# A change to a kernel

A Trainium2 kernel in Tile for eight cores. Each change is traced through the code before it is run; then its result is given, and at the end why.

## The inputs

From the reference program:

~~~python
D_MODEL = 1024
BATCH = 1
SEQ = 1024
DEPTH = 4
N_MIXERS = 3
BLOCK_Q = 128
EPS = 1e-6
GLA_HEADS = 4
GLA_KEY_DIM = D_MODEL // 2
GLA_VAL_DIM = D_MODEL
GLA_DK = GLA_KEY_DIM // GLA_HEADS
GLA_DV = GLA_VAL_DIM // GLA_HEADS
GLA_GATE_RANK = 16
GLA_GATE_NORMALIZER = 16.0
GLA_CHUNK = 64
GLA_IN = 2 * GLA_KEY_DIM + 2 * GLA_VAL_DIM + GLA_GATE_RANK
MLA_HEADS = 16
MLA_Q_RANK = 256
MLA_KV_RANK = 128
MLA_NOPE = 128
MLA_ROPE = 64
MLA_V = 128
MLA_WIDTH = MLA_HEADS * MLA_V
MLA_IN = MLA_Q_RANK + MLA_KV_RANK + MLA_ROPE + MLA_WIDTH
ROPE_THETA = 10000.0
SB_HEADS = 16
SB_HEAD_DIM = 64
SB_WIDTH = SB_HEADS * SB_HEAD_DIM
SB_IN = 4 * SB_WIDTH
N_GLA_LAYERS = (DEPTH + 2) // 3
N_MLA_LAYERS = (DEPTH + 1) // 3
N_SB_LAYERS = DEPTH // 3
kernel_name = "interleaved_gla_mla_stickbreaking_trunk"
_drawn_inputs = setup_float32
def setup_float32(seed: int = 0) -> dict:
    key = jax.random.key(0)
    ks = jax.random.split(key, 20)
    def w(k, shape, fan_in):
        return jax.random.normal(k, shape, jnp.float32) * (fan_in ** -0.5)
    def gain(k, shape):
        return 1.0 + 0.01 * jax.random.normal(k, shape, jnp.float32)
    nA, nB, nC = N_GLA_LAYERS, N_MLA_LAYERS, N_SB_LAYERS
    return {
        "x": jax.random.normal(ks[0], (BATCH, SEQ, D_MODEL), jnp.float32),
        "norm_g": gain(ks[1], (DEPTH, D_MODEL)),
        "final_g": gain(ks[2], (D_MODEL,)),
        "gla_w_in": w(ks[3], (nA, D_MODEL, GLA_IN), D_MODEL),
        "gla_w_gate2": w(ks[4], (nA, GLA_GATE_RANK, GLA_KEY_DIM), GLA_GATE_RANK),
        "gla_b_gate": 0.1 * jax.random.normal(ks[5], (nA, GLA_KEY_DIM), jnp.float32),
        "gla_norm_g": gain(ks[6], (nA, GLA_DV)),
        "gla_w_out": w(ks[7], (nA, GLA_VAL_DIM, D_MODEL), GLA_VAL_DIM),
        "mla_w_in": w(ks[8], (nB, D_MODEL, MLA_IN), D_MODEL),
        "mla_q_norm_g": gain(ks[9], (nB, MLA_Q_RANK)),
        "mla_kv_norm_g": gain(ks[10], (nB, MLA_KV_RANK)),
        "mla_w_uq": w(ks[11], (nB, MLA_Q_RANK, MLA_HEADS * (MLA_NOPE + MLA_ROPE)), MLA_Q_RANK),
        "mla_w_ukv": w(ks[12], (nB, MLA_KV_RANK, MLA_HEADS * (MLA_NOPE + MLA_V)), MLA_KV_RANK),
        "mla_w_out": w(ks[13], (nB, MLA_WIDTH, D_MODEL), MLA_WIDTH),
        "sb_w_in": w(ks[14], (nC, D_MODEL, SB_IN), D_MODEL),
        "sb_w_out": w(ks[15], (nC, SB_WIDTH, D_MODEL), SB_WIDTH),
    }
def setup_float32(seed=0):
    import zlib
    import numpy as np
    out = dict(_drawn_inputs(seed))
    spreads = {}
    factors = {'norm_g': 2.99,
     'final_g': 5.568,
     'gla_norm_g': 6.571,
     'mla_q_norm_g': 8.0,
     'mla_kv_norm_g': 8.0}
    for name, (base, spread) in spreads.items():
        noise = np.random.default_rng([zlib.crc32(name.encode()), seed]).standard_normal(out[name].shape)
        drawn = base * np.exp(spread * noise) if base else spread * noise
        out[name] = __import__('jax').numpy.asarray(drawn.astype(out[name].dtype))
    for name, factor in factors.items():
        out[name] = (out[name] * factor).astype(out[name].dtype)
    return out
def setup_inputs():
    return {k: jnp.asarray(v).astype(jnp.bfloat16) for k, v in setup_float32(0).items()}
~~~

## The kernel

This version passes the check below. Parts that the changes do not touch are left out, as marked.

~~~python
import contextlib
import numpy as np
import ml_dtypes
import concourse.bass as bass
from concourse import mybir
from concourse.libnrt import PhysicalAddress, get_dma_mask_from_physical
from concourse.replica_groups import logical_to_physical_core_id
DT = mybir.dt.bfloat16
H = mybir.dt.float16
F32 = mybir.dt.float32
AF = mybir.ActivationFunctionType
ALU = mybir.AluOpType
AX = mybir.AxisListType
G8 = [list(range(8))]
MESH = ("core_a", "core_b", "hbm")
EPS = 1e-6
NEG = -1e30
class Op:
    def __init__(self, fn, durs, deps=(), acq=None, prio=0, delay=0.0, after=0.0, pen=0.0, kind=128):
        self.fn, self.durs, self.deps = fn, durs, list(deps)
        self.acq = (acq, 1) if isinstance(acq, str) else acq
        self.prio, self.delay, self.after, self.pen, self.kind = prio, delay, after, pen, kind
        self.frees, self.end, self.eng = [], None, None
def run_ops(ops, slots):
# ... lines 25 to 27 left out
    todo = list(ops)
# ... lines 29 to 31 left out
    while todo:
# ... lines 33 to 52 left out
        _, op, eng, t, dur, taken = best
# ... lines 54 to 97 left out
def kernel(tc, ins, outs):
    nc = tc.nc
    with (
        tc.sbuf_pool(name="wts", bufs=1) as wp,
        tc.sbuf_pool(name="act", bufs=1) as ap,
        tc.sbuf_pool(name="work", bufs=2) as kp,
    ):
        ET = mybir.EngineType
        with tc.manual_schedule(engines={ET.PE, ET.Activation, ET.DVE, ET.Pool}):
            _build(tc, nc, ins, outs[0], wp, ap, kp)
def _build(tc, nc, ins, out, wp, ap, kp):
# ... lines 109 to 116 left out
    def banks(n1, n2, ns=0):
        with tc.psum_pool(name="ps", bufs=1, reuse_waits="tile") as pp:
            cur.pp, cur.n1, cur.n2, cur.ns = pp, n1, n2, ns
            yield
    def b1(shape, dt=F32):
        return cur.pp.tile(shape, dt, name="b1", tag="b1", bufs=cur.n1)
    def bs(shape, dt=F32):
        return cur.pp.tile(shape, dt, name="bs", tag="bs", bufs=cur.ns)
    def b2(shape, dt=F32):
        return cur.pp.tile(shape, dt, name="b2", tag="b2", bufs=cur.n2)
    x = ap.tile([128, 1024], F32, name="x")
    g0row = wp.tile([128, 1024], DT, name="gain", tag="gain", bufs=2)
# ... lines 129 to 134 left out
    wide = kp.tile([128, 512], H, name="s2_3", tag="s2_3", bufs=1)
# ... lines 136 to 139 left out
    xb = kp.tile([128, 1024], DT, name="xb", tag="h", bufs=1)
    nc.sync.dma_start(out=xb[:], in_=ins["x"][0])
    cst = wp.tile([128, 1160], DT, name="cst")
    cst16 = wp.tile([128, 512], H, name="cst16")
    ident, _, m1, cm, mla_neg, sb_neg, ntri, nones, mend = (cst[:, 128 * i:128 * i + 128] for i in range(9))
    m2 = cst[:, 1152:1160]
    ident16, hident, xident, oident = (cst16[:, 128 * i:128 * i + 128] for i in range(4))
    SPL = [(0, 512), (512, 256), (768, 256)]
    inflight = []
    cfg = K()
    cfg.depth = 4
    cfg.behind = None
    def wload(out, in_):
        i = nc.sync.dma_start(out=out, in_=in_)
        if cfg.behind is not None:
            tc.add_manual_dep(i.ins, cfg.behind.ins.name,
                              mybir.DependencyInfo(mybir.DependencyClass.Sync, mybir.DependencyReason.DATA),
                              reason="loads behind an exchange")
            cfg.behind = None
        if len(inflight) >= cfg.depth:
            tc.add_manual_dep(i.ins, inflight[-cfg.depth].ins.name,
                              mybir.DependencyInfo(mybir.DependencyClass.Sync, mybir.DependencyReason.DATA),
                              reason="bounded loads in flight")
        if inflight:
            tc.add_manual_dep(i.ins, inflight[-1].ins.name,
                              mybir.DependencyInfo(mybir.DependencyClass.NoSync, mybir.DependencyReason.SCHED_ONLY),
                              reason="loads in order")
        inflight.append(i)
        return i
    def bcast_row(src, n, name):
        t = wp.tile([128, n], DT, name=name)
        nc.sync.dma_start(out=t[:], in_=src.to_broadcast([128, n]))
        return t
    gB = [None] * 5
    def load_gain(i):
        src = ins["norm_g"][i:i + 1, :] if i < 4 else ins["final_g"][:].unsqueeze(0)
        t = wp.tile([128, 1024], DT, name="gain", tag="gain", bufs=2)
        (nc.sync.dma_start if i == 0 else wload)(out=t[:], in_=src.to_broadcast([128, 1024]))
        gB[i] = t
    def s2(i, shape, dt=DT):
# ... lines 180 to 194 stand in the diff
            nc.sync.dma_start(out=w.g2[16:17], in_=ins["gla_b_gate"][j:j + 1, :])
        w.part = [None] * 4
        for i, lo, n in ((1, 512, 512), (2, 1024, 1024), (0, 0, 512), (3, 2048, 1024)):
            t = wp.tile([128, 8, n], DT, name=f"gla_w{i}", tag=f"gla_w{i}")
            m = 1024 if i == 2 else 512
            st = 1024 // m
            for c in range(0, n, m):
                for k in range(0, 8, st):
                    wload(out=t[:, k:k + st, c:c + m], in_=win[:, k:k + st, lo + c:lo + c + m])
                    if i == 2 and k == 3 and j == 0:
                        wload(out=cst[:, 256:512], in_=d_pack[:, 256:512])
                    if i == 1 and k == 2:
                        small()
                        if j == 0:
                            nc.sync.dma_start(out=cst[:, 1024:1160], in_=d_pack[:, 1024:1160])
            w.part[i] = t
# ... lines 211 to 217 stand in the diff
        if j == 0:
            for o, n in SPL:
                st = 1024 // n
                for k in range(0, 8, st):
                    wload(out=w.out[:, k:k + st, o:o + n], in_=wo[:, k:k + st, o:o + n])
        else:
            for k in range(8):
                wload(out=w.out[:, k], in_=wo[:, k])
    def load_mla():
        w = K()
        win = ins["mla_w_in"][0].rearrange("(k p) n -> p k n", p=128)
        w.lat = wp.tile([128, 8, 512], DT, name="mla_lat", tag="mla_lat")
        for k in range(0, 8, 2):
            wload(out=w.lat[:, k:k + 2, 0:448], in_=win[:, k:k + 2, 0:448])
        w.uq = wp.tile([128, 2, 384], DT, name="mla_uq")
        wload(out=w.uq[:], in_=ins["mla_w_uq"][0].rearrange("(k p) n -> p k n", p=128))
        w.ukv = wp.tile([128, 512], DT, name="mla_ukv")
        nc.sync.dma_start(out=w.ukv[:], in_=ins["mla_w_ukv"][0])
        w.gq = bcast_row(ins["mla_q_norm_g"][0:1, :], 256, "gq")
        w.gkv = bcast_row(ins["mla_kv_norm_g"][0:1, :], 128, "gkv")
        w.tok = wp.tile([128, 128], H, name="tabtok")
        nc.sync.dma_start(out=w.tok[:], in_=d_tok[bass.ds(pid * 128, 128), :])
        wload(out=cst[:, 0:128], in_=d_pack[:, 0:128])
        wload(out=cst[:, 512:1024], in_=d_pack[:, 512:1024])
        w.tab = wp.tile([128, 2048], H, name="tabt")
        wload(out=w.tab[:], in_=d_tabt[:, :])
        w.g = [wp.tile([128, 8, 1024], DT, name=f"mla_g{i}", tag=f"slotC{i}") for i in range(2)]
        mla_gate(w, 0, 0)
        return w
    def mla_gate(w, i, c):
        win = ins["mla_w_in"][0].rearrange("(k p) n -> p k n", p=128)
        if True:
            for k in range(0, 8, 2):
                wload(out=w.g[i][:, k:k + 2, c:c + 512],
                      in_=win[:, k:k + 2, 448 + 1024 * i + c:960 + 1024 * i + c])
    def load_mla_rest(w):
# ... lines 254 to 258 left out
        wo = ins["mla_w_out"][0].rearrange("(k p) n -> p k n", p=128)
        for i in range(8):
            t = wp.tile([128, 2, 1024], DT, name=f"mla_out{i}", tag=f"slotD{i}")
            for k in range(2):
                wload(out=t[:, k], in_=wo[:, 2 * i + k])
            w.out.append(t)
    def mla_swaps(w):
        nc.gpsimd.tensor_copy(w.lat[:, :, 448:480], w.lat[:, :, 416:448])
        nc.gpsimd.tensor_copy(w.lat[:, :, 480:512], w.lat[:, :, 384:416])
        w.qr = wp.tile([128, 2, 128], DT, name="mla_qr")
        w.qs = wp.tile([128, 2, 128], DT, name="mla_qs")
# ... lines 270 to 274 left out
    sbw = ins["sb_w_in"][0].rearrange("(k p) n -> p k n", p=128)
    def load_sb_qkv(w):
# ... lines 277 to 280 left out
        w.k = wp.tile([128, 8, 1024], DT, name="sb_k", tag="gla_w2")
        cols(w.k, 1024, 1024)
        w.q = wp.tile([128, 8, 1024], DT, name="sb_q", tag="gla_w3")
        cols(w.q, 0, 1024)
        w.v = []
        for i in range(2):
            w.v.append(wp.tile([128, 8, 512], DT, name=f"sb_v{i}", tag=f"gla_w{i}"))
            cols(w.v[i], 2048 + 512 * i, 512)
    def load_sb_g(w):
        w.g = wp.tile([128, 8, 1024], DT, name="sb_g", tag="slotC0")
        for k in range(8):
            wload(out=w.g[:, k], in_=sbw[:, k, 3072:4096])
    def load_sb_out(w):
        w.out = wp.tile([128, 8, 1024], DT, name="sb_out", tag="slotB")
        wo = ins["sb_w_out"][0].rearrange("(k p) n -> p k n", p=128)
# ... lines 296 to 305 left out
    def rstd_of(ssq, n, width, eps=EPS):
        ms = kp.tile([128, n], F32, name="ms", tag="ms", bufs=4)
        nc.vector.tensor_scalar(ms[:], ssq, 1.0 / width, eps, op0=ALU.mult, op1=ALU.add)
        r = kp.tile([128, n], F32, name="rstd", tag="rstd", bufs=4)
        nc.gpsimd.tensor_tensor(out=r[:], in0=ms[:], in1=nhalf[:, 0:n], op=ALU.pow)
        return r
    def warm(n):
        p = b1([128, 512])
        for i in range(n):
            nc.tensor.matmul(p[:], ident16, cst16[:], start=i == 0, stop=i == n - 1)
    class Norm:
        def __init__(self, gb, slot=None):
            self.gb = gb
            self.ssq = kp.tile([128, 3], F32, name="ssq", tag="ssq")
            self.xg = kp.tile([128, 1024], H, name="xg", tag="xg", bufs=1)
            self.junk = kp.tile([128, 512], DT, name="junk", tag="junk", bufs=1)
            self.part = kp.tile([128, 1], F32, name="part", tag="part")
            if slot is not None:
                self.raw = s2(slot, [128, 8, 128], H)
        def piece(self, i, add, gain=None):
            o, n = SPL[i]
            sl = slice(o, o + n)
            if gain is None:
                gain = self.gb[:, sl]
            if add is not None:
                nc.vector.tensor_tensor(out=x[:, sl], in0=x[:, sl], in1=add, op=ALU.add)
                src = x[:, sl]
            else:
                src = xb[:, sl]
            nc.scalar.activation(self.junk[:, 0:n], src, AF.Square, scale=1.0 / 512, accum_out=self.ssq[:, i:i + 1])
            nc.vector.scalar_tensor_tensor(out=self.xg[:, sl], in0=src, scalar=0.0625, in1=gain,
                                           op0=ALU.mult, op1=ALU.mult)
# ... lines 338 to 340 left out
        def tr(self, i):
            o, n = SPL[i]
            c, m = o // 128, n // 128
            pt = b1([128, m, 128], H)
            for k in range(m):
                nc.tensor.transpose(pt[:, k], self.xg[:, 128 * (c + k):128 * (c + k) + 128], ident16)
            if i == 0:
                nc.scalar.copy(self.raw[:, c:c + m], pt[:])
            else:
                nc.vector.tensor_copy(self.raw[:, c:c + m], pt[:])
        def pieces(self, adds, gains=(None,) * 3):
            if adds[0] is None:
                for i in range(3):
                    self.piece(i, None, gains[i])
# ... lines 355 to 358 left out
            self.piece(0, adds[0], gains[0])
            self.piece(1, adds[1], gains[1])
            if self.raw is not None:
                self.tr(0)
            self.piece(2, adds[2], gains[2])
# ... lines 364 to 367 left out
        def rstd(self):
            self.ms = kp.tile([128, 1], F32, name="ms", tag="ms", bufs=4)
            nc.vector.tensor_tensor(out=self.ms[:], in0=self.ssq[:, 2:3], in1=self.part[:], op=ALU.add)
            self.r = kp.tile([128, 1], F32, name="nrstd", tag="nrstd")
            nc.gpsimd.tensor_tensor(out=self.r[:], in0=self.ms[:], in1=nhalf[:, 0:1], op=ALU.pow)
        def last(self):
            self.tr(2)
            self.dg = kp.tile([128, 128], H, name="ndg", tag="dg", bufs=4)
            nc.vector.tensor_scalar(self.dg[:], ident16, self.r[:], None, op0=ALU.mult)
        def rows(self):
            p = b1([128, 128])
            nc.tensor.matmul(p[:], ones[:], self.dg[:], start=True, stop=True)
            rB = self.rB = ap.tile([128, 128], F32, name="rB", tag="rB")
            nc.scalar.copy(rB[:], p[:])
        def norm_T(self, *engs):
            rB = self.rB
            hT = kp.tile([128, 8, 128], H, name="hT", tag="hT")
            for c, eng in zip((0, 4), engs):
                eng.tensor_tensor(out=hT[:, c:c + 4], in0=self.raw[:, c:c + 4],
                                        in1=rB[:].unsqueeze(1).to_broadcast([128, 4, 128]), op=ALU.mult)
            return hT
    def transpose_to(dst, src, n):
        for c in range(0, n, 4):
            m = min(4, n - c)
            pt = b1([128, m, 128], H)
            for i in range(m):
                nc.tensor.transpose(pt[:, i], src[:, 128 * (c + i):128 * (c + i) + 128], ident16)
            if c % 8 == 0:
                nc.vector.tensor_copy(dst[:, c:c + m], pt[:])
            else:
                nc.scalar.copy(dst[:, c:c + m], pt[:])
    def out_proj(lhs, w, groups, gb, slot, gains=(None,) * 3):
        po = [b1([128, 512]) for _ in range(3)]
        last = groups[-1][-1]
        first = groups[0][0]
        nm = Norm(gb, slot)
        for ks in groups:
            for i, (o, n) in enumerate(SPL):
                for k in ks:
                    nc.tensor.matmul(po[i][:, 0:n], lhs(k), w(k)[:, o:o + n], start=k == first, stop=k == last)
        nm.pieces([po[i][:, 0:n] for i, (o, n) in enumerate(SPL)], gains)
        return nm
    def gla(nm, w, gb, first, slot, hook):
        early = 4
# ... lines 412 to 417 stand in the diff
        rcv = s2(7, [128, 8, 65], F32)
        sin = s2(9, [128, 8, 128], H)
        coll = tc.collective(replica_groups=G8, shared_outs=[rcv[:], sin[:]], sems=2)
        cc = coll.__enter__()
        raw = nm.raw
        pk = b1([128, 512])
        def kmm(ks):
            for k in ks:
                nc.tensor.matmul(pk[:], raw[:, k], w.part[1][:, k], start=k == 0, stop=k == 7)
        nm.last()
        if not first:
# ... lines 429 to 434 stand in the diff
        if not first:
            nm.rows()
        nc.vector.tensor_tensor(out=alT[0:16], in0=pa[:], in1=nm.rB[0:16], op=ALU.mult)
        hT = nm.norm_T(nc.gpsimd, nc.vector if first else nc.gpsimd)
        pv = {}
        v = s2(3, [128, 1024], H)
        def vmm(o, n, ks, evac=True):
            if o not in pv:
                pv[o] = b1([128, n])
            for k in ks:
                nc.tensor.matmul(pv[o][:], raw[:, k], w.part[2][:, k, o:o + n], start=k == 0, stop=k == 7)
            if ks[-1] == 7 and evac:
                nc.scalar.activation(v[:, o:o + n], pv[o][:], AF.Copy, scale=nm.r[:])
        def vall(ks):
            for k in ks:
                for o, n in SPL:
                    vmm(o, n, [k], False)
        if first:
            kmm(range(0, 3))
        else:
            vmm(0, 512, range(0, 3))
        pz = b1([128, 512])
        nc.tensor.matmul(pz[:], alT[:], w.g2[:], start=True, stop=True)
        sp = s2(10, [128, 512], H)
# ... lines 459 to 464 stand in the diff
            for h in hs:
                for k in range(8):
                    nc.tensor.matmul(p[:, h], w.part[i][:, k, 128 * h:128 * h + 128], hT[:, k],
                                     start=k == 0, stop=k == 7)
        def pc_mm():
            pc = b1([128, 4, 128])
            for h in range(4):
                nc.tensor.matmul(pc[:, h], sp[:, 128 * h:128 * h + 128], m1, start=True, stop=True)
            return pc
        def em_ep(pc):
            cq = s2(0, [128, 4, 128], F32)
            em = s2(17 if first else 1, [128, 4, 128], F32)
            ep = s2(2, [128, 4, 128], F32)
            nc.vector.tensor_scalar(cq[:], pc[:], 42.0, -42.0, op0=ALU.min, op1=ALU.max)
            nc.scalar.activation(em[:], cq[:], AF.Exp, scale=-1.0)
            nc.scalar.activation(ep[:], cq[:], AF.Exp)
            return em, ep
        pd = b1([128, 512])
        nc.tensor.matmul(pd[:], mend, sp[:], start=True, stop=True)
        paux = b1([128, 4, 8])
        for h in range(4):
# ... lines 486 to 491 stand in the diff
        nc.scalar.activation(eaux[:], paux[:], AF.Exp)
        kdec = s2(11, [128, 512], H)
# ... lines 494 to 500 stand in the diff
        sndb, rcvb = snd.bitcast(H), rcv.bitcast(H)
        nc.vector.tensor_copy(
            snd[:, :, 64:65].rearrange("p (h e) o -> p h e o", e=2),
            eaux[:, :, 6:7].unsqueeze(2).to_broadcast([128, 4, 2, 1]))
        if first:
            for h in range(4):
                o = 256 * h
                src = pv[0][:, o:o + 256] if h < 2 else pv[o][:]
                if h < 2:
                    nc.scalar.activation(v[:, o:o + 256], src, AF.Copy, scale=nm.r[:])
                else:
                    nc.vector.tensor_scalar(v[:, o:o + 256], src, nm.r[:], None, op0=ALU.mult)
            parts = ((0, 1, nc.scalar.copy), (2, 1, nc.vector.tensor_copy), (1, 1, nc.scalar.copy),
                     (3, 1, nc.vector.tensor_copy))
        else:
            vmm(512, 256, range(8))
            vmm(768, 256, range(8))
            parts = ((0, 2, nc.vector.tensor_copy), (2, 1, nc.vector.tensor_copy), (3, 1, nc.scalar.copy))
        if first:
            pkT = b1([128, 4, 128])
            proj_T(pkT, 1, range(1))
        for h0, m, copy in parts:
            p = b1([128, m, 256])
            for h in range(h0, h0 + m):
                nc.tensor.matmul(p[:, h - h0], kdec[:, 128 * h:128 * h + 128], v[:, 256 * h:256 * h + 256],
                                 start=True, stop=True)
            copy(sndb[:, 2 * h0:2 * h0 + 2 * m, 0:128], p[:].rearrange("p h (e c) -> p (h e) c", e=2))
        if not first:
            pc = pc_mm()
        n = cc.remote_dma_broadcast_einops(rcv[:], snd[:], remote_sem=cc.sems[0], rearrange="R p S c -> S p R c")
        cc.wait_inc(cc.sems[0], n, acquire=[rcv[:]])
        if not first:
            em, ep = em_ep(pc)
        if not first:
# ... lines 535 to 541 left out
        nc.vector.tensor_tensor(out=kf[:], in0=pkT[:], in1=em[:], op=ALU.mult)
# ... lines 543 to 547 left out
        nc.gpsimd.tensor_tensor(out=kx[:, 0], in0=kf[:, :, 0:64],
                                in1=eaux[:, :, 4:5].to_broadcast([128, 4, 64]), op=ALU.mult)
        nc.gpsimd.tensor_tensor(out=klo[:, 0], in0=kf[:], in1=khi[:, 0], op=ALU.subtract)
        def q_scaled():
            nc.vector.scalar_tensor_tensor(out=qf[:], in0=pqT[:], scalar=128.0 ** -0.5, in1=ep[:],
                                           op0=ALU.mult, op1=ALU.mult)
            nc.scalar.copy(khi[:, 1], qf[:])
        nc.vector.tensor_copy(snd2[:, 1], rcvb[:, 0, 0:128])
        for r in range(2, 8):
            for e in range(2):
                sl = slice(64 * e, 64 * e + 64)
                nc.vector.scalar_tensor_tensor(out=snd2[:, r, sl], in0=snd2[:, r - 1, sl],
                                               scalar=rcv[:, r - 1, 64:65], in1=rcvb[:, r - 1, sl],
                                               op0=ALU.mult, op1=ALU.add)
# ... lines 562 to 566 left out
        nc.gpsimd.tensor_tensor(out=kx[:, 1], in0=qf[:, :, 64:128],
                                in1=eaux[:, :, 5:6].to_broadcast([128, 4, 64]), op=ALU.mult)
        nc.vector.tensor_tensor(out=klo[:, 1], in0=qf[:], in1=khi[:, 1], op=ALU.subtract)
        qt = s2(15, [128, 4, 128], H)
        nc.gpsimd.tensor_tensor(out=qt[:].rearrange("p h (e t) -> p h e t", e=2),
                                in0=qf[:].rearrange("p h (e t) -> p h e t", e=2),
                                in1=eaux[:, :, 0:2].unsqueeze(3).to_broadcast([128, 4, 2, 64]), op=ALU.mult)
        sgT = s2(4, [128, 8, 128], H)
# ... lines 575 to 591 left out
                    nc.tensor.matmul(pgs[c][:, m], w.part[3][:, k, 128 * (c + m):128 * (c + m) + 128], hT[:, k],
                                     start=k == 0 and m == 0, stop=k == 7 and m == 3, skip_group_check=True)
            if ks[-1] == 7:
                gate_th(c)
        def gate_th(c):
            th = s2(5, [128, 4, 128], H) if c == 0 else s2(11, [128, 4, 128], H)
            nc.scalar.activation(th[:], pgs[c][:], AF.Tanh, scale=0.5)
            gates.append((c, th, pgs[c]))
        def diag_of(i, h, rs):
            dg = kp.tile([128, 128], H, name="odg", tag="dg", bufs=4)
            if i:
                nc.scalar.activation(dg[:], oident, AF.Copy, scale=rs[:, h:h + 1])
            else:
                nc.vector.tensor_scalar(dg[:], oident, rs[:, h:h + 1], None, op0=ALU.mult)
            return dg
        def gate_ends():
            while gates:
                c, th, p = gates.pop(0)
                nc.vector.scalar_tensor_tensor(out=sgT[:, c:c + 4], in0=th[:], scalar=1.0, in1=p[:],
                                               op0=ALU.add, op1=ALU.mult)
        if first:
            gate_k(0, range(8))
        else:
            gate(0, early)
        pat = b1([128, 4, 128])
        for h in range(4):
            for e in range(2):
                sl = slice(64 * e, 64 * e + 64)
                trip = [(khi, khi), (klo, khi), (khi, klo)]
                for i, (ka, qa) in enumerate(trip):
                    nc.tensor.matmul(pat[sl, h, sl], ka[:, 0, h, sl], qa[:, 1, h, sl], start=i == 0, stop=i == 2)
        for h in range(4):
            nc.tensor.matmul(pat[0:64, h, 64:128], kx[:, 0, h], kx[:, 1, h], start=True, stop=True)
        nc.scalar.copy(at[0:64, :, 64:128], pat[0:64, :, 64:128])
        for e in range(2):
# ... lines 627 to 633 stand in the diff
            gate(early, done - early)
        po = [b1([128, 2, 256]) for _ in range(2)]
        for h in range(4):
            nc.tensor.matmul(po[h // 2][:, h % 2], at[:, h], v[:, 256 * h:256 * h + 256], start=h % 2 == 0, stop=False,
                             skip_group_check=True)
        for h in range(4):
            nc.tensor.matmul(po[h // 2][:, h % 2], qt[:, h], sin[:, 2 * h:2 * h + 2].rearrange("p a b -> p (a b)"),
# ... lines 641 to 689 stand in the diff
            for k in range(8):
                nc.tensor.matmul(pg[:, i], wgt[:, k, 128 * (c + i):128 * (c + i) + 128], hT[:, k],
                                 start=k == 0, stop=k == 7)
        th = s2(11 + (c // 4) % 2, [128, 4, 128], H)
        nc.scalar.activation(th[:], pg[:], AF.Tanh, scale=0.5)
        def end():
            nc.vector.scalar_tensor_tensor(out=dst, in0=th[:], scalar=1.0, in1=pg[:], op0=ALU.add, op1=ALU.mult)
        return end
    def mla(nm, w):
        latT = wp.tile([128, 4, 8, 128], H, name="latT", tag="gla_w1")
        coll = tc.collective(replica_groups=G8, shared_outs=[latT[:]], sems=2)
        cc = coll.__enter__()
        lat = kp.tile([128, 512], H, name="lat", tag="s2_7", bufs=1)
        lsnd = kp.tile([128, 4, 128], H, name="lsnd", tag="s2_8", bufs=1)
        plA, plB = b1([128, 256]), b1([128, 256])
        def lmm(p, o, ks):
            for k in ks:
                nc.tensor.matmul(p[:], nm.raw[:, k], w.lat[:, k, o:o + 256], start=k == 0, stop=k == 7)
        nm.last()
        lmm(plA, 256, range(8))
        lmm(plB, 0, range(8))
        epx = kp.tile([128, 1], F32, name="epx", tag="epx")
        nc.vector.tensor_scalar(epx[:], nm.ms[:], EPS, None, op0=ALU.mult)
        junk = kp.tile([128, 256], DT, name="gjunk", tag="gjunk", bufs=1)
        t1 = kp.tile([128, 64], F32, name="t1", tag="t1", bufs=1)
        t2 = kp.tile([128, 64], F32, name="t2", tag="t2", bufs=1)
        ssq = kp.tile([128, 2], F32, name="lssq", tag="lssq")
        sgT = [s2(15 + i, [128, 8, 128], H) for i in range(2)]
        def lat_T(a):
            pt = b2([128, 2, 128], H)
            for i in range(2):
                o = 256 * a + 128 * i
                nc.tensor.transpose(pt[:, i], lat[:, o:o + 128], ident16)
            nc.scalar.copy(lsnd[:, 2 * a:2 * a + 2], pt[:])
        nc.scalar.activation(junk[:, 0:128], plA[:, 0:128], AF.Square, accum_out=ssq[:, 1:2])
        nc.scalar.activation(junk[:], plB[:], AF.Square, accum_out=ssq[:, 0:1])
        nm.rows()
        rA = rstd_of(ssq[:, 1:2], 1, 128.0, epx[:])
        for t, o in ((t1, 0), (t2, 64)):
            nc.vector.scalar_tensor_tensor(out=t[:], in0=plA[:, 128 + o:192 + o], scalar=nm.r[:], in1=w.tok[:, o:o + 64],
                                           op0=ALU.mult, op1=ALU.mult)
        for i in range(2):
            nc.vector.tensor_tensor(out=lat[:, 384 + 64 * i:448 + 64 * i], in0=t1[:], in1=t2[:], op=ALU.add)
        nc.vector.scalar_tensor_tensor(out=lat[:, 256:384], in0=plA[:, 0:128], scalar=rA[:], in1=w.gkv[:],
                                       op0=ALU.mult, op1=ALU.mult)
        rB = rstd_of(ssq[:, 0:1], 1, 256.0, epx[:])
        nc.vector.scalar_tensor_tensor(out=lat[:, 0:256], in0=plB[:], scalar=rB[:], in1=w.gq[:],
                                       op0=ALU.mult, op1=ALU.mult)
# ... lines 738 to 759 left out
        for h in range(2):
            osnds.append(s2(9 + 2 * h, [128, 8, 128], H))
            rec.append(s2(10 + 2 * h, [128, 8, 128], H))
# ... lines 763 to 765 left out
        def op(fn, durs, deps=(), **kw):
            o = Op(fn, durs, deps, **kw)
            ops.append(o)
            return o
        def copy(dst, src, scale=None):
            def fn(eng):
                if eng == "act":
                    if scale is None:
                        nc.scalar.copy(dst(), src())
                    else:
                        nc.scalar.mul(dst(), src(), scale)
                elif scale is None:
                    nc.vector.tensor_copy(dst(), src())
                else:
                    nc.vector.tensor_scalar(dst(), src(), scale, None, op0=ALU.mult)
            return fn
        def evac(n, dst, src, dep, scale=None, prio=0, engs=("act", "dve")):
            durs = {"act": 0.055 + 0.00083 * n, "dve": 0.07 + 0.00104 * n}
            o = op(copy(dst, src, scale), {e: durs[e] for e in engs}, [dep], prio=prio)
            dep.frees.append(o)
# ... lines 786 to 806 left out
        KP = [[None] * 2 for _ in range(2)]
        QP = [[None] * 2 for _ in range(2)]
        QR = [[None] * 2 for _ in range(2)]
# ... lines 810 to 822 left out
        def add_rope(c, prio):
            sl = slice(512 * c, 512 * c + 512)
            ms = []
            ts = K()
            for i, (wt, off) in enumerate(((w.qr, 0), (w.qs, 1024))):
                t = K()
                o = op(mm_q(wt, 0, c, t), {"pe": 1024 * COL}, acq="b1", after=T_Q, prio=prio)
                def mul(eng, t=t, i=i, off=off):
                    d = s2((6 if c else 8) - 1 + i, [128, 512], H)
                    setattr(ts, "ab"[i], d)
                    nc.vector.tensor_tensor(out=d[:], in0=t.p[:], in1=w.tab[:, off + 512 * c:off + 512 * c + 512], op=ALU.mult)
                m = op(mul, {"dve": 0.61}, [o], prio=prio)
                o.frees.append(m)
                ms.append(m)
            for h in range(2):
                def add(eng, h=h):
                    hs = slice(64 * h, 64 * h + 64)
                    (nc.vector if eng == "dve" else nc.gpsimd).tensor_tensor(
                        out=qr[h][hs, sl], in0=ts.a[hs], in1=ts.b[hs], op=ALU.add)
# ... lines 842 to 856 left out
        st = [K() for _ in units]
        OE = [[], []]
        def add_unit(u):
# ... lines 860 to 862 left out
            qs = slice(128 * i, 128 * i + 128)
# ... lines 864 to 871 left out
            def rowmax(eng):
                T.nb = kp.tile([128, 1], F32, name="nb", tag="nb", bufs=4)
                nc.vector.tensor_reduce(T.nb[:], T.ps[:, 0:nk], axis=AX.X, op=ALU.max, negate=True)
            def expu(eng):
                T.pe = s2(5 + u % 2, [128, 1024], H)
                T.ls = kp.tile([128, 1], F32, name="ls", tag="ls", bufs=4)
                nc.scalar.activation(T.pe[:, 0:nk], T.ps[:, 0:nk], AF.Exp, bias=T.nb[:], accum_out=T.ls[:])
            def diag(eng):
                rc = kp.tile([128, 1], F32, name="rc", tag="rc", bufs=4)
                nc.vector.reciprocal(rc[:], T.ls[:])
                T.dg = kp.tile([128, 128], H, name="dg", tag="dg", bufs=4)
                nc.vector.tensor_scalar(T.dg[:], hident, rc[:], None, op0=ALU.mult)
# ... lines 884 to 893 left out
            T.s.frees.append(T.e)
            T.d = op(diag, {"dve": 0.36}, [T.e], prio=p + 3)
            T.ts, T.evs, T.pp = [], [], {}
            for c in range(0, i + 1, 4):
# ... lines 898 to 909 left out
                if u > 1:
                    ev.deps.append(st[u - 2].pv)
                else:
                    ev.deps += [QR[hh][0] for hh in range(2)]
                if c:
                    ev.deps.append(T.evs[0])
                if u > 1:
                    o.deps.append(st[u - 2].pv)
                T.ts.append(o)
                T.evs.append(ev)
            def pv(eng):
                T.po = b1([128, 128])
                for j in range(i + 1):
                    nc.tensor.matmul(T.po[:], vv[j // 4][:, j % 4, 128 * h:128 * h + 128], T.ptt[:, j],
                                     start=j == 0, stop=j == i)
            T.pv = op(pv, {"pe": COL * nk}, T.evs + VP, acq="b1", prio=p + 6)
            OE[h].append(evac(128, lambda: osnds[h][:, i], lambda: T.po[:], T.pv, prio=p + 7))
        for u in range(NU):
            add_unit(u)
        def gated(h):
            for i in range(2):
                nc.vector.tensor_tensor(out=rec[h][:, 4 * i:4 * i + 4], in0=rec[h][:, 4 * i:4 * i + 4],
                                        in1=sgT[i][:].rearrange("p (r h) t -> p r h t", h=2)[:, :, h], op=ALU.mult)
        def add_gate(m, after, prio):
# ... lines 934 to 939 left out
            def act(eng):
                t.th = kp.tile([128, 128], H, name="th1", tag="th1")
                nc.scalar.activation(t.th[:], t.p[:], AF.Tanh, scale=0.5)
            def end(eng):
                nc.vector.scalar_tensor_tensor(out=sgT[b][:, r], in0=t.th[:], scalar=1.0, in1=t.p[:],
                                               op0=ALU.add, op1=ALU.mult)
# ... lines 946 to 948 left out
            o.frees.append(e)
            gates.append(e)
        gates = []
        by_head = [[], []]
        for n, m in enumerate((0, 2, 1, 3, 4, 6, 8, 10, 12, 14, 5, 7, 9, 11, 13, 15)):
            add_gate(m, 0.0 if m < 4 else 7.0 + 3.2 * ((m - 4) // 4), 500 + 2 * n)
            by_head[m % 2].append(gates[-1])
        def add_out(c, dep):
# ... lines 957 to 964 left out
            o.frees.append(op(add, {"dve": 0.34}, [o], prio=601))
# ... lines 966 to 979 left out
        run_ops(ops, {"b1": 4, "b2": 2})
        return rec, gated
    def mla_out(w, rec, gated, gb):
# ... lines 983 to 985 left out
        return out_proj(lambda k: rec[k % 2][:, k // 2], lambda k: w.out[k // 2][:, k % 2], [ks], gb, 9)
    def sbk(nm, w, gb):
        rk, rq, rv = s2(3, [128, 8, 128], H), s2(2, [128, 8, 128], H), s2(13, [128, 8, 128], H)
        def exchange(dst, src):
            with tc.collective(replica_groups=G8, shared_outs=[dst[:]], sems=1) as cc:
                n = cc.remote_dma_broadcast_einops(dst[:], src[:], remote_sem=cc.sems[0], rearrange="R p S t -> S p R t")
# ... lines 992 to 994 left out
        pks = [b1([128, 4, 128]) for _ in range(2)]
# ... lines 996 to 1004 left out
        for c in (0, 4):
            nc.vector.tensor_tensor(out=snd[:, c:c + 4], in0=pks[c // 4][:],
                                    in1=nm.rB[:].unsqueeze(1).to_broadcast([128, 4, 128]), op=ALU.mult)
# ... lines 1008 to 1012 left out
        for c in (0, 4):
# ... lines 1014 to 1020 left out
            else:
                nc.vector.tensor_scalar(snd[:, c:c + 4], p[:], 0.125, None, op0=ALU.mult)
# ... lines 1023 to 1026 left out
        sgT = s2(15, [128, 8, 128], H)
        sps = [[None] * 8 for _ in range(2)]
        acc = [[None] * 8 for _ in range(2)]
        for h in range(2):
            groups = [(0, 1), (2, 3, 4), (5, 6, 7)]
            for gi, g in enumerate(groups):
                n = sum(1024 - 128 * j for j in g)
                t = wp.tile([128, n], H, name=f"sp{h}{gi}", tag=f"slotD{4 + 2 * h + gi}") if gi < 2 else s2(h, [128, n], H)
# ... lines 1035 to 1038 left out
            for gi, g in enumerate([(0, 1), (2, 3, 4, 5, 6)]):
                n = sum(896 - 128 * j for j in g)
                t = wp.tile([128, n], H, name=f"acc{h}{gi}", tag=f"slotD{2 * h + gi}")
# ... lines 1042 to 1051 left out
        def op(fn, durs, deps=(), **kw):
            o = Op(fn, durs, deps, **kw)
            ops.append(o)
# ... lines 1055 to 1059 left out
        def scores(T, j, c, e, stop, accl=None):
            T.p = [b1([128, 512]) for _ in range(2)]
            for h in range(2):
                hs = slice(64 * h, 64 * h + 64)
                nc.tensor.matmul(T.p[h][:, 0:e - c], kT[hs, 128 * j:128 * j + 128], qT[hs, c:e], start=True, stop=stop)
            if accl is not None:
                lo = 128 * j
                for h in range(2):
                    hs = slice(64 * h, 64 * h + 64)
# ... lines 1069 to 1071 left out
        for c in range(2):
            V = K()
            vops = []
            for i in range(4):
# ... lines 1076 to 1080 left out
                vops.append(op(vmm, {"pe": 0.53}, vops[-1:], acq="b1" if i == 0 else None, prio=500 + 10 * c + i))
            def vev(eng, V=V, c=c):
                nc.vector.tensor_copy(vsnd[:, 4 * c:4 * c + 4], V.p[:].rearrange("p (a b) -> p a b", a=4))
            vevs.append(op(vev, {"dve": 0.61}, [vops[-1]], prio=5))
            vops[0].frees.append(vevs[-1])
# ... lines 1086 to 1091 left out
        for m in range(8):
# ... lines 1093 to 1099 left out
            g.append(op(gmm, {"pe": 0.53}, (gops[0] + gops[1])[-1:], acq="b1" if m % 4 == 0 else None,
# ... lines 1101 to 1106 left out
        for j in range(7, -1, -1):
            lo = 128 * j
            SP[j] = [[], []]
            for c, e in chunks(j):
# ... lines 1111 to 1113 left out
                for h in range(2):
# ... lines 1115 to 1117 left out
                    o.frees.append(f)
                    soft.append(f)
                    SP[j][h].append(f)
                    if c == lo:
                        SP[j][h].append(op(lambda eng, h=h, j=j: causal(sps[h][j][:, 0:128]), {"pool": 0.3}, [f],
                                           prio=10 * n1 + 2))
                n1 += 1
            if j < 7:
                n = 896 - 128 * j
                for h in range(2):
                    lo_s, hi_s = slice(64 * h, 64 * h + 64), slice(64 - 64 * h, 128 - 64 * h)
# ... lines 1129 to 1145 left out
        for b in range(2):
            t = K()
            def th(eng, b=b, t=t):
                t.th = s2(11 + b, [128, 4, 128], H)
                nc.scalar.activation(t.th[:], G[b].p[:], AF.Tanh, scale=0.5)
            def end(eng, b=b, t=t):
                nc.vector.scalar_tensor_tensor(out=sgT[:, 4 * b:4 * b + 4], in0=t.th[:], scalar=1.0, in1=G[b].p[:],
                                               op0=ALU.add, op1=ALU.mult)
            a = op(th, {"act": 0.48}, [table, gops[b][-1]], prio=950)
            gops[b][0].frees.append(op(end, {"dve": 0.61}, [a], prio=950))
# ... lines 1156 to 1158 left out
        P.o, P.first = {}, {}
        pvs = []
        evs = []
        for u, (j, c, e) in enumerate(pairs):
# ... lines 1163 to 1182 left out
            for h in range(2):
# ... lines 1184 to 1187 left out
                s_op.frees.append(x_op)
                aops.append(x_op)
# ... lines 1190 to 1198 left out
            pvs.append(op(pv, {"pe": 2 * (n // 128) * 0.034}, aops + [vdone] + pvs[-1:], prio=q + 4,
                          acq="b1" if (j, e) in ((3, 512), (7, 1024)) else None))
            if pvs[-1].acq:
                P.first[c // 512] = pvs[-1]
            if j == 0:
                b = c // 512
                def oev(eng, b=b):
                    if eng == "dve":
                        nc.vector.tensor_scalar(osnd[:, 4 * b:4 * b + 4], P.o[b][:], 0.5, None, op0=ALU.mult)
                    else:
                        nc.scalar.mul(osnd[:, 4 * b:4 * b + 4], P.o[b][:], 0.5)
                evs.append(op(oev, {"dve": 0.61, "act": 0.48}, [pvs[-1]], prio=q + 5))
                P.first[b].frees.append(evs[-1])
        run_ops(ops, {"b1": 8})
# ... lines 1213 to 1215 left out
        warm(9)
        ogT = kp.tile([128, 8, 128], H, name="sogT", tag="hT")
        for c in (0, 4):
            pt = b1([128, 4, 128], H)
            for i in range(4):
                nc.tensor.transpose(pt[:, i], orcv[:, c + i], ident16)
            nc.vector.tensor_tensor(out=ogT[:, c:c + 4], in0=pt[:], in1=sgT[:, c:c + 4], op=ALU.mult)
        return out_proj(lambda k: ogT[:, k], lambda k: w.out[:, k], [list(range(8))], gb, 13)
    with banks(8, 0):
# ... lines 1225 to 1231 left out
        gp = [b1([128, 512]) for _ in range(2)]
# ... lines 1233 to 1248 left out
    def open_final():
        ya.extend(wp.tile([128, 8, w], DT, name=f"ya{i}", tag=f"slotD{i}") for i in range(NP))
# ... lines 1251 to 1258 left out
    y = kp.tile([128, 1024], DT, name="y", tag="h", bufs=1)
    nc.vector.tensor_scalar(y[:], nm.xg[:], nm.r[:], None, op0=ALU.mult)
# ... lines 1261 to 1265 left out
        to = PhysicalAddress.from_phys(phys[0], node_id=arm.node_id_4)
# ... lines 1267 to 1276 left out
~~~

## The check

Each version is built for the chip and then run in the instruction-level simulator with its race detector on. The run must end, and the outputs must be finite and agree with the reference within bounds. A version can fail by a data race, a semaphore race, a deadlock, NaN or inf, wrong values, a read of memory that it has not written, or a refusal by the build. The simulator fills memory that was never written with NaN and refuses most reads of bytes that still belong to an earlier tile. Tile gives a tile its slot at its first write; tiles of one tag take their slots in the order in which the code first writes them, while other ready work may be reordered; a deadlock over slots is found when the kernel is built. The race detector takes semaphore waits and drains, with what follows from them, as order. Queue order serves between TensorE's matmuls and transposes, except in the row-tile case below; on another engine it does not order a compute instruction's write after an earlier compute instruction's read, whatever the distance. It also counts as data races, when nothing orders them, two engines on one PSUM bank and 32-partition quadrant, reads included; two matmuls from different row tiles of one tiling mode into one bank and quadrant; and two Pool instructions in which different Q7 cores both read or both write the same 16 partitions, the cores being counted from each operand's start partition. A wait on an engine's compute instruction covers its earlier compute instructions. Most reads of SBUF or PSUM bytes last written under another tensor's name are refused, padding included.

## Change 1, to the kernel above

~~~diff
--- before.py
+++ after.py
@@ -180,15 +180,12 @@
         return kp.tile(shape, dt, name=f"s2_{i}", tag=f"s2_{i}", bufs=1)
     nc.sync.dma_start(out=g0row[0:1, :], in_=ins["norm_g"][0:1, :])
     nc.sync.dma_start(out=ident16, in_=d_id16[:, :])
-    for t, f in ((hident, 0.5), (xident, 512.0), (oident, 8.0)):
-        nc.gpsimd.tensor_scalar(t, ident16, f, None, op0=ALU.mult)
     g1row = wp.tile([128, 1024], DT, name="gain", tag="gain", bufs=2)
-    nc.gpsimd.memset(g1row[:], 0.0)
     def load_gla(j, w):
         win = ins["gla_w_in"][j].rearrange("(k p) n -> p k n", p=128)
         w.a = wp.tile([128, 8, 16], DT, name="gla_a", tag="gla_a")
         w.g2 = wp.tile([17, 512], DT, name="gla_g2", tag="gla_g2")
-        w.gn = wp.tile([128, 256], DT, name="gla_gn", tag="gla_gn")
+        w.gn = wp.tile([128, 2], DT, name="gla_gn", tag="gla_gn")
         def small():
             nc.sync.dma_start(out=w.a[:], in_=win[:, :, 3072:3088])
             nc.sync.dma_start(out=w.g2[0:16], in_=ins["gla_w_gate2"][j])
@@ -211,7 +208,7 @@
             if i == 2 and j == 0:
                 nc.sync.dma_start(out=g1row[0:1, :], in_=ins["norm_g"][1:2, :])
             if i == 3:
-                nc.sync.dma_start(out=w.gn[:], in_=ins["gla_norm_g"][j:j + 1, :].to_broadcast([128, 256]))
+                nc.sync.dma_start(out=w.gn[:], in_=ins["gla_norm_g"][j].rearrange("(c p) -> p c", p=128))
     def load_gla_out(w, j, tag_out):
         w.out = wp.tile([128, 8, 1024], DT, name="gla_out", tag=tag_out)
         wo = ins["gla_w_out"][j].rearrange("(k p) n -> p k n", p=128)
@@ -412,6 +409,8 @@
         alT = kp.tile([17, 128], H, name="alT", tag="alT", bufs=1)
         at = s2(14, [128, 4, 128], H)
         snd2 = s2(8, [128, 8, 128], H)
+        if first:
+            nc.gpsimd.memset(g1row[:], 0.0)
         nc.gpsimd.memset(alT[:], 1.0)
         nc.gpsimd.memset(at[64:128, :, 0:64], 0.0)
         nc.gpsimd.memset(snd2[:, 0], 0.0)
@@ -429,6 +428,8 @@
             kmm(range(8))
         if first:
             nm.rows()
+            for t, f in ((hident, 0.5), (xident, 512.0), (oident, 8.0)):
+                nc.gpsimd.tensor_scalar(t, ident16, f, None, op0=ALU.mult)
         pa = b1([16, 128])
         for k in range(8):
             nc.tensor.matmul(pa[:], w.a[:, k], raw[:, k], start=k == 0, stop=k == 7)
@@ -459,6 +460,7 @@
         nc.scalar.activation(sp[:], pz[:], AF.Softplus, scale=-1.0)
         if first:
             kmm(range(3, 8))
+            vall(range(0, 2))
         else:
             vmm(0, 512, range(3, 7))
         def proj_T(p, i, hs):
@@ -486,6 +488,7 @@
             nc.tensor.matmul(paux[:, h], sp[:, 128 * h:128 * h + 128], m2, start=True, stop=True)
         if first:
             pc = pc_mm()
+            vall(range(2, 3))
         ed = s2(1, [128, 512], F32)
         nc.scalar.activation(ed[:], pd[:], AF.Exp)
         eaux = kp.tile([128, 4, 8], F32, name="eaux", tag="eaux", bufs=1)
@@ -494,7 +497,7 @@
         nc.vector.scalar_tensor_tensor(out=kdec[:], in0=pk[:], scalar=nm.r[:], in1=ed[:], op0=ALU.mult, op1=ALU.mult)
         if first:
             em, ep = em_ep(pc)
-            vall(range(8))
+            vall(range(3, 8))
         else:
             vmm(0, 512, range(7, 8))
         snd = s2(6, [128, 8, 65], F32)
@@ -627,7 +630,7 @@
             sl = slice(64 * e, 64 * e + 64)
             nc.vector.tensor_tensor(out=at[sl, :, sl], in0=pat[sl, :, sl],
                                     in1=cm[sl, sl].unsqueeze(1).to_broadcast([64, 4, 64]), op=ALU.mult)
-        done = max(early + 1, 2)
+        done = 6
         if first:
             gate_k(4, range(0, 4))
         else:
@@ -641,49 +644,46 @@
                              start=False, stop=h % 2 == 1, skip_group_check=True)
         gssq = kp.tile([128, 4], F32, name="gssq", tag="gssq")
         junk = kp.tile([128, 256], DT, name="gjunk", tag="gjunk", bufs=1)
+        junk2 = kp.tile([128, 256], DT, name="gjunk2", tag="junk", bufs=1)
         og = s2(2, [128, 1024], H)
         ogT = kp.tile([128, 8, 128], H, name="ogT", tag="hT")
-        rs = []
-        def og_of(b):
-            nc.vector.scalar_tensor_tensor(out=og[:, 512 * b:512 * b + 512].rearrange("p (a c) -> p a c", a=2),
-                                           in0=po[b][:], scalar=0.0625,
-                                           in1=w.gn[:].unsqueeze(1).to_broadcast([128, 2, 256]),
-                                           op0=ALU.mult, op1=ALU.mult)
-        def squares(b):
-            for h in (2 * b, 2 * b + 1):
-                nc.scalar.activation(junk[:], po[b][:, h % 2], AF.Square, accum_out=gssq[:, h:h + 1])
-        dgs = []
+        gn = kp.tile([128, 2], F32, name="gn32", tag="gn32", bufs=1)
+        nc.vector.tensor_copy(gn[:], w.gn[:])
         gate_ends()
-        squares(0)
-        og_of(1)
-        rs.append(rstd_of(gssq[:, 0:2], 2, 256.0))
-        squares(1)
-        og_of(0)
-        rs.append(rstd_of(gssq[:, 2:4], 2, 256.0))
+        for h in range(2):
+            nc.scalar.activation(junk[:], po[0][:, h], AF.Square, accum_out=gssq[:, h:h + 1])
+            nc.vector.scalar_tensor_tensor(out=junk2[:], in0=po[1][:, h], scalar=1.0, in1=po[1][:, h],
+                                           op0=ALU.mult, op1=ALU.mult, accum_out=gssq[:, 2 + h:3 + h])
+        rs = rstd_of(gssq[:], 4, 256.0)
+        nc.scalar.activation(og[:, 512:1024], po[1][:].rearrange("p a c -> p (a c)"), AF.Copy, scale=0.0625)
+        nc.vector.tensor_scalar(og[:, 0:512], po[0][:].rearrange("p a c -> p (a c)"), 0.0625, None, op0=ALU.mult)
         hook()
         if first:
             gate_k(4, range(4, 8))
         else:
             gate(done, 8 - done)
-        dgs += [diag_of(0, h, rs[0]) for h in range(2)]
-        gate_ends()
-        dgs += [diag_of(1, h, rs[1]) for h in range(2)]
+        dgs = [diag_of(h // 2, h, rs) for h in range(4)]
         if not first:
-            warm(3)
-        pts = [b1([128, 4, 128]) for _ in range(2)]
-        for k in range(8):
-            nc.tensor.matmul(pts[k // 4][:, k % 4], og[:, 128 * k:128 * k + 128], dgs[k // 2][:], start=True, stop=True)
+            warm(2)
         for b in range(2):
-            nc.vector.tensor_tensor(out=ogT[:, 4 * b:4 * b + 4], in0=pts[b][:], in1=sgT[:, 4 * b:4 * b + 4], op=ALU.mult)
+            pt = b1([128, 4, 128])
+            for k in range(4 * b, 4 * b + 4):
+                nc.tensor.matmul(pt[:, k % 4], og[:, 128 * k:128 * k + 128], dgs[k // 2][:], start=True, stop=True)
+            if b:
+                gate_ends()
+            for e in range(2):
+                sl = slice(4 * b + e, 4 * b + e + 3, 2)
+                nc.vector.scalar_tensor_tensor(out=ogT[:, sl], in0=pt[:, e:e + 3:2], scalar=gn[:, e:e + 1],
+                                               in1=sgT[:, sl], op0=ALU.mult, op1=ALU.mult)
         gains = (None,) * 3
         if first:
             gp = [b1([128, 512]) for _ in range(2)]
             for c in range(2):
                 nc.tensor.matmul(gp[c][:], ones[:], g1row[:, 512 * c:512 * c + 512], start=True, stop=True)
             gains = [gp[o // 512][:, o % 512:o % 512 + n] for o, n in SPL]
-        warm(6 if first else 4)
+        warm(6 if first else 2)
         return out_proj(lambda k: ogT[:, k], lambda k: w.out[:, k],
-                        [list(range(8))], gb, slot, gains)
+                        [[0, 2, 1, 3, 4, 6, 5, 7]], gb, slot, gains)
     def gate_T(hT, wgt, c, dst):
         pg = b1([128, 4, 128])
         for i in range(4):
~~~

### Trace

1. The diff, in order.
 - Setup: the three Pool `tensor_scalar` writes of `hident`, `xident`, `oident` and `nc.gpsimd.memset(g1row[:], 0.0)` leave the setup. `w.gn` shrinks from [128,256] to [128,2].
 - `load_gla`: the `w.gn` load becomes a strided "(c p) -> p c" load.
 - `gla` head: under `if first`, the `g1row` memset appears. After `nm.rows()`, the three scaled identities appear.
 - `vall(range(8))` splits into 0–1, 2 and 3–7, so the three `pv` banks of tag `b1` open earlier.
 - `done` becomes 6.
 - Squares: heads 0, 1 on ScalarE; heads 2, 3 on VectorE into `junk2` (tag `junk`). There is one `rstd_of` of width 4, `og` loses the gain, and `gn32` is new.
 - Tail: `pt` opens per half, the gain enters as a scalar, the second `gate_ends` moves, the warm counts change, and the last `out_proj` takes a new k order.

2. `g1row`: who writes it, and in which order? The remaining writers are `nc.sync.dma_start(out=g1row[0:1, :], in_=ins["norm_g"][1:2, :])` in `load_gla` at `i == 2 and j == 0`, and the memset of all 128 partitions in `gla`. The reader is `nc.tensor.matmul(gp[c][:], ones[:], g1row[:, 512 * c:512 * c + 512], ...)`. It forms a sum over partitions, so it broadcasts row 0 provided that rows 1–127 are zero.

3. Could `load_gla(0, ...)` be traced after the memset? The call site is left out. However, `gla` reads `w.part[1]` in `kmm`, `w.a` in the `pa` loop and `w.part[2]` in `vmm`, all of them attributes that `load_gla` sets. `load_gla` is a plain function whose loop over `i` issues all four weight loads and the `g1row` load before it returns. Between the memset and the first reads stand allocations, memsets, the opening of the collective, `nm.last()`, `nm.rows()` and the three scaled identities; none is a load call. `hook()` comes far later, after `w.part` has been used. The row load therefore precedes the memset in program order.

4. Consequence: Tile keeps the write-after-write in trace order, so the memset waits for the DMA and then zeroes partition 0 as well. Before the change the memset came first and the DMA filled row 0. At the read, all 128 rows are 0, so `gp[0]` and `gp[1]` are 0 in all 512 columns. `gains` is three zero slices.

5. Following that: `out_proj(..., gains)` calls `piece`, where `gain` is not None, so `xg[:, sl]` = src × 0.0625 × 0 = 0 for columns 0–511, 512–767 and 768–1023. `raw` then holds zeros. In the next layer, `mla`, `plA` and `plB` are 0. The sum of squares is 0, but `rstd_of` adds `epx = EPS * ms`, and `ms` comes from `x`, which is positive. The power stays finite and `lat` is 0. Scores are 0 and each `Exp` sum is at least 1, so the reciprocal is finite. Values are 0 and the gate product is 0. The MLA layer adds nothing to `x`. No NaN arises on the printed path; the output lacks one whole layer, whose kv gain carries a factor 8.

6. New VectorE squares: `scalar_tensor_tensor(out=junk2[:], in0=po[1][:, h], scalar=1.0, in1=po[1][:, h], ...)`. Both tensor inputs lie in PSUM. The Trainium skill's PSUM page says a VectorE instruction may take at most one tensor input from PSUM, and that with two trn2 reads the second as zeros without an error. By that, `gssq[:, 2:4]` is 0, and the rstd for heads 2 and 3 becomes (1e-6)^-0.5 = 1000 instead of the true value. This is a second source of wrong values, unless the builder refuses the operands. No printed line decides which.

7. `junk2` shares tag `junk` with `Norm.junk`, [128,512] bf16, bufs 1. The earlier Norm's activations are over before `po` exists, and the next Norm's are traced after. The slot is big enough and this closes.

8. Scaled identities: `oident` is read in `diag_of`, traced after the new writes; `hident` is read in `mla`, also later. `warm` reads `cst16[:]`, all 512 columns. The printed `warm` calls in `gla` and `sbk` code come after the writes. Whether an omitted line calls it earlier cannot be told. Pool reads and writes SBUF only, so the operands are legal.

9. `b1` banks for `first`: with `pk`, `pz`, three `pv`, `pd`, `paux` and `pc` the live count is 8 at most. The `rows` and `pa` banks have readers (`rB`, `alT`) traced before. `pz` is released by the Softplus into `sp`, which `pd` itself needs. Eight suffice. The accumulation over k still runs 0, 1, then 2, then 3–7, with `start=k == 0` and `stop=k == 7`, one bank per `pv` tile.

10. Gain layout: column c of `gn` holds gain 128c + p. Chunk k of `og` is head k // 2, half k % 2. For b=1, e=1 the slice is 5, 7 against `pt` 1, 3 and `gn[:, 1:2]`: consistent. `gate_ends` for c=4 is traced before b=1 reads `sgT[:, 4:8]`; c=0 is ended by the earlier call. The inputs are one PSUM tensor, one SBUF tensor and an fp32 scalar, so they are legal.

11. `out_proj` order [0,2,1,3,4,6,5,7]: `first` = 0 and `last` = 7, so start and stop still fall on the ends, and each k occurs once. The `w.gn` load moves 256 two-byte elements, far under the 65,535 descriptors per engine.

12. Weighing: the zeroed gain row holds on every schedule, since Tile itself orders the memset after the load, and it ends in finite wrong numbers. The two-PSUM-input squares point the same way on the chip; a refusal by the build over them is the main alternative. Forecast: the run completes with finite outputs that miss the MLA layer's contribution and disagree with the reference.

Verdict before the run: it gives wrong values (chance of passing: 3 in 100).

### Result

The version was refused by the build.

~~~text
AssertionError: scalar_tensor_tensor: in0 and in1 cannot both be in PSUM; an instruction reads at most one non-scalar input from PSUM (copy one to SBUF first)
~~~

## Trying a fix

Step 6 found it: the refused scalar_tensor_tensor takes po[1][:, h] as in0 and in1, both PSUM. The 0.0625 copy in og, made first, serves as in1 with scalar 16.0. Step 4's zeroed g1row is a second fault; its memset goes ahead of the row load.

~~~diff
--- before.py
+++ after.py
@@ -207,4 +207,5 @@
             w.part[i] = t
             if i == 2 and j == 0:
+                nc.gpsimd.memset(g1row[:], 0.0)
                 nc.sync.dma_start(out=g1row[0:1, :], in_=ins["norm_g"][1:2, :])
             if i == 3:
@@ -410,6 +411,4 @@
         at = s2(14, [128, 4, 128], H)
         snd2 = s2(8, [128, 8, 128], H)
-        if first:
-            nc.gpsimd.memset(g1row[:], 0.0)
         nc.gpsimd.memset(alT[:], 1.0)
         nc.gpsimd.memset(at[64:128, :, 0:64], 0.0)
@@ -651,10 +650,11 @@
         nc.vector.tensor_copy(gn[:], w.gn[:])
         gate_ends()
+        nc.scalar.activation(og[:, 512:1024], po[1][:].rearrange("p a c -> p (a c)"), AF.Copy, scale=0.0625)
         for h in range(2):
             nc.scalar.activation(junk[:], po[0][:, h], AF.Square, accum_out=gssq[:, h:h + 1])
-            nc.vector.scalar_tensor_tensor(out=junk2[:], in0=po[1][:, h], scalar=1.0, in1=po[1][:, h],
+            nc.vector.scalar_tensor_tensor(out=junk2[:], in0=po[1][:, h], scalar=16.0,
+                                           in1=og[:, 512 + 256 * h:768 + 256 * h],
                                            op0=ALU.mult, op1=ALU.mult, accum_out=gssq[:, 2 + h:3 + h])
         rs = rstd_of(gssq[:], 4, 256.0)
-        nc.scalar.activation(og[:, 512:1024], po[1][:].rearrange("p a c -> p (a c)"), AF.Copy, scale=0.0625)
         nc.vector.tensor_scalar(og[:, 0:512], po[0][:].rearrange("p a c -> p (a c)"), 0.0625, None, op0=ALU.mult)
         hook()
~~~

Each square now has one PSUM and one SBUF input, and 16 times 0.0625 restores the plain square up to fp16 rounding. The memset precedes the row load, so row 0 keeps its gain. No tile or bank is added. Remaining risks are that accum_out on this VectorE form does not sum, and that a left-out line reads the moved identities before Pool writes them. A pass is more likely than not. Chance of passing: 72 in 100.

The patched version passed the check.

The run confirms that the builder takes the new operands and that the outputs agree, with the `accum_out` sums in use; nothing was run on a chip. The patch cures the refusal. The `g1row` move follows from the code, but no run tested it alone. "Each square now has one PSUM and one SBUF input" holds only for heads 2 and 3. Given up: the VectorE squares now wait for ScalarE's `og` copy, and the memset leaves `gla`.

## Why change 1 failed

The deciding rule is that a VectorE instruction reads at most one tensor input from PSUM. The builder asserts it when the instruction is created, so no program is produced, and the Trainium skill's PSUM page gives the same limit. Before the change the squares ran on ScalarE, each `activation` with the single tensor input `po[b][:, h % 2]`, so the limit could not be reached.

The trace in hindsight. Step 6 found the instruction and left open whether "the builder refuses the operands", and step 12 ranked finite wrong numbers first. The choice could be made: a refusal precedes any value, the check lists a refusal by the build among the failures, and two PSUM inputs are operands that the rules do not allow. Taking the silent zero read as the likelier outcome assumed, unchecked, that the builder lets the operands through. No line printed before the run shows that assertion, but both operands being `po[1][:, h]` was enough to put the refusal first.

Steps 2 to 5 on `g1row` remain sound as reasoning: the load of row 0 is traced before the memset in `gla`, so the memset would wipe it. The refusal came before any values, so no run shows this. The patched version traces the memset ahead of the load.

Step 9's "8 at most" holds: `pk`, `pz`, three `pv`, `pd`, `paux` and `pc` add up to eight, and the patched version, which passed, keeps the same split of `vall`. Step 6's figure of 1000 for the rstd is right for a zero sum and `EPS` 1e-6.

To carry over. For a VectorE instruction with two tensor inputs, such as a square moved from ScalarE, check the memory of both: two from PSUM break the one-PSUM-input rule, in which pointer scalars do not count. Here the build's refusal came before any wrong value.
